# A change to a kernel

A Trainium2 kernel in Tile. Each change is traced through the code before it is run; then its result is given, and at the end why.

## The reference

~~~python
import numpy as np
def setup_inputs():
    batch, n_heads, seq_len, head_dim = 4, 8, 1024, 64
    return {
        "q": np.random.randn(batch, n_heads, seq_len, head_dim).astype(np.float32) * 0.1,
        "k": np.random.randn(batch, n_heads, seq_len, head_dim).astype(np.float32) * 0.1,
        "v": np.random.randn(batch, n_heads, seq_len, head_dim).astype(np.float32) * 0.1,
        "bias": np.random.randn(1, 1, seq_len, seq_len).astype(np.float32) * 0.1,
    }
def reference(q: np.ndarray, k: np.ndarray, v: np.ndarray, bias: np.ndarray) -> np.ndarray:
    head_dim = q.shape[-1]
    scale = 1.0 / np.sqrt(head_dim)
    scores = scale * np.matmul(q, k.transpose(0, 1, 3, 2))
    scores = scores + bias
    scores_max = np.max(scores, axis=-1, keepdims=True)
    attn = np.exp(scores - scores_max) / (np.sum(np.exp(scores - scores_max), axis=-1, keepdims=True) + 1e-8)
    return np.matmul(attn, v).astype(np.float32)
import numpy as _np_drawn
_drawn = setup_inputs
def setup_inputs():
    _np_drawn.random.seed(101306910)
    return _drawn()
~~~

## The kernel

This version passes the check below.

~~~python
from contextlib import ExitStack
import concourse.bass as bass
import concourse.tile as tile
from concourse import mybir
from concourse.masks import make_identity
from concourse._compat import with_exitstack
F32 = mybir.dt.float32
BF = mybir.dt.bfloat16
ACTF = mybir.ActivationFunctionType
ALU = mybir.AluOpType
@with_exitstack
def kernel_body(
    ctx: ExitStack,
    tc: tile.TileContext,
    q: bass.AP,
    k: bass.AP,
    v: bass.AP,
    bias: bass.AP,
    out: bass.AP,
):
    nc = tc.nc
    B, H, S, D = q.shape
    P = 128
    NCH = S // P
    D1 = D + 1
    NP = B * H // 2
    scale = 1.0 / (D ** 0.5)
    HQ = S // 2
    QC = NCH // 2
    qf = q.rearrange("b (g t) (p c) d -> (b g) p t (c d)", t=2, p=P)
    kf = k.rearrange("b (g t) (p c) d -> (b g) p t (c d)", t=2, p=P)
    vf = v.rearrange("b (g t) (p c) d -> (b g) p t c d", t=2, p=P)
    of = out.rearrange("b h (p c) d -> (b h) p c d", p=P)
    bf_ = bias.rearrange("a b (p c) k -> p (a b c) k", p=P)
    consts = ctx.enter_context(tc.tile_pool(name="consts", bufs=1))
    raw = ctx.enter_context(tc.tile_pool(name="raw", bufs=3))
    kvp = ctx.enter_context(tc.tile_pool(name="kvp", bufs=3))
    ep = ctx.enter_context(tc.tile_pool(name="ep", bufs=12))
    op = ctx.enter_context(tc.tile_pool(name="op", bufs=2))
    small = ctx.enter_context(tc.tile_pool(name="small", bufs=4))
    ps_s = ctx.enter_context(tc.tile_pool(name="ps_s", bufs=2, space=bass.MemoryType.PSUM))
    ps_x = ctx.enter_context(tc.tile_pool(name="ps_x", bufs=1, space=bass.MemoryType.PSUM))
    ident = consts.tile([P, P], BF)
    warm = consts.tile([P, 1], F32)
    btraw = consts.tile([P, NCH, S], BF)
    eb = consts.tile([P, 2, NCH, HQ], BF)
    mask = consts.tile([P, 2, HQ], BF)
    vall = consts.tile([P, 2 * NP, NCH, D1], BF)
    k0f = consts.tile([P, 2, QC, D], F32)
    q0f = [consts.tile([P, QC, D], F32, name=f"q0f{t}") for t in range(2)]
    zeros = consts.tile([P, HQ], BF)
    raws = {}
    trs = {}
    def load_qk(pr):
        qr = raw.tile([P, 2, NCH, D], BF, name="qr")
        kr = raw.tile([P, 2, NCH, D], BF, name="kr")
        nc.gpsimd.dma_start(out=kr.rearrange("p t c d -> p t (c d)"), in_=kf[pr])
        nc.gpsimd.dma_start(out=qr.rearrange("p t c d -> p t (c d)"), in_=qf[pr])
        raws[pr] = (qr, kr)
    def load_v(pr):
        for t in range(2):
            nc.gpsimd.dma_start(out=vall[:, 2 * pr + t, :, :D], in_=vf[pr, :, t])
    def transpose_pe(pr, which, half, tag):
        src = raws[pr][which]
        px = ps_x.tile([P, QC, P], BF, tag=tag, name="px")
        for c in range(QC):
            for t in range(2):
                nc.tensor.transpose(px[t * D:(t + 1) * D, c, :], src[:, t, half * QC + c, :], ident[:])
        if (pr, which) not in trs:
            trs[(pr, which)] = (kvp.tile([P, NCH, P], BF, name="kT") if which else
                                kvp.tile([P, 2, NCH * P], BF, name="qT"))
        dst = trs[(pr, which)]
        def copy():
            if which == 0:
                nc.vector.tensor_tensor(dst[:, :, half * HQ:(half + 1) * HQ],
                                        px.rearrange("p c q -> p (c q)").unsqueeze(1).to_broadcast([P, 2, HQ]),
                                        mask[:], op=ALU.mult)
            else:
                nc.vector.tensor_copy(dst[:, half * QC:(half + 1) * QC, :], px[:])
        return copy
    banks = [(pr, h, qh, kc) for pr in range(NP) for qh in range(2) for kc in range(NCH) for h in range(2)]
    NB = len(banks)
    slots = [[0], [1, 2]] + [list(range(i, min(i + 3, NB))) for i in range(3, NB, 3)]
    NS = len(slots)
    ET = 6
    etiles = {}
    def e_at(b, n):
        if b // ET not in etiles:
            etiles[b // ET] = ep.tile([P, ET, HQ], BF, name="E")
        return etiles[b // ET][:, b % ET:b % ET + n, :]
    def s_slot(g):
        ps = ps_s.tile([P, 3, HQ], F32, tag="s", name="ps")
        sl = slots[g]
        n = len(sl)
        for j, b in enumerate(sl):
            pr, h, qh, kc = banks[b]
            qT, kT = trs[(pr, 0)], trs[(pr, 1)]
            nc.tensor.matmul(ps[:, j, :], kT[:, kc, :], qT[:, h, qh * HQ:(qh + 1) * HQ],
                             start=True, stop=True)
        nc.scalar.activation(e_at(sl[0], n), ps[:, :n, :], ACTF.Exp, scale=scale)
    def b_slot(qh, k0):
        ps = ps_s.tile([P, 3, 2 * HQ], BF, tag="s", name="pb").rearrange("p b (j q) -> p (b j) q", j=2)
        for j in range(4):
            for i in range(QC):
                nc.tensor.transpose(ps[:, j, i * P:(i + 1) * P],
                                    btraw[:, qh * QC + i, :].rearrange("p (kp kc) -> p kc kp", kc=NCH)[:, k0 + j, :],
                                    ident[:])
        nc.scalar.activation(eb[:, qh, k0:k0 + 4, :], ps[:, :4, :], ACTF.Exp)
    def mul_pair(b, n=2):
        pr, h, qh, kc = banks[b]
        e = e_at(b, n)
        nc.vector.tensor_tensor(e, e, eb[:, qh, kc:kc + 1, :].to_broadcast([P, n, HQ]), op=ALU.mult)
    oalls = {}
    po = {}
    def av_bank(b):
        pr, h, qh, kc = banks[b]
        if kc == 0:
            po[h] = ps_x.tile([P, QC, D1], F32, tag="xa" if h == 0 else "xb", name="po")
        acc = po[h]
        e = e_at(b, 1)
        for i in range(QC):
            nc.tensor.matmul(acc[:, i, :], e[:, 0, i * P:(i + 1) * P], vall[:, 2 * pr + h, kc, :],
                             start=(kc == 0 and i == 0), stop=(kc == NCH - 1), skip_group_check=True)
        if kc < NCH - 1:
            return None
        def evac():
            if qh == 0:
                oalls[h] = op.tile([P, NCH, D], F32, tag=f"o{h}", name="oall")
            oall = oalls[h]
            rs = small.tile([P, QC, 1], F32, name="rs")
            nc.vector.reciprocal(rs[:], acc[:, :, D:D1])
            nc.vector.tensor_tensor(oall[:, qh * QC:(qh + 1) * QC, :], acc[:, :, :D],
                                    rs[:].to_broadcast([P, QC, D]), op=ALU.mult)
            if qh == 1:
                nc.sync.dma_start(out=of[2 * pr + h], in_=oall[:])
        return evac
    av_order = []
    for u in range(0, NB, 16):
        av_order += [u + 2 * i for i in range(8)] + [u + 2 * i + 1 for i in range(8)]
    with tc.manual_schedule():
        nc.sync.dma_start(out=k0f[:, :, :2].rearrange("p t c d -> p t (c d)"), in_=kf[0][:, :, :2 * D])
        nc.scalar.dma_start(out=q0f[0].rearrange("p c d -> p (c d)"), in_=qf[0][:, 0, :QC * D])
        nc.sync.dma_start(out=q0f[1].rearrange("p c d -> p (c d)"), in_=qf[0][:, 1, :QC * D])
        nc.sync.dma_start(out=k0f[:, :, 2:].rearrange("p t c d -> p t (c d)"), in_=kf[0][:, :, 2 * D:QC * D])
        nc.vector.memset(warm[:], 0.0)
        nc.vector.memset(zeros[:], 0.0)
        nc.scalar.activation(warm[:], warm[:], ACTF.Exp)
        make_identity(nc, ident[:])
        qr0 = raw.tile([P, 2, NCH, D], BF, name="qr")
        kr0 = raw.tile([P, 2, NCH, D], BF, name="kr")
        raws[0] = (qr0, kr0)
        kT0 = kvp.tile([P, NCH, P], BF, name="kT")
        qT0 = kvp.tile([P, 2, NCH * P], BF, name="qT")
        trs[(0, 0)], trs[(0, 1)] = qT0, kT0
        nc.gpsimd.dma_start(out=kr0[:, :, QC:, :].rearrange("p t c d -> p t (c d)"), in_=kf[0][:, :, QC * D:])
        nc.gpsimd.dma_start(out=qr0[:, :, QC:, :].rearrange("p t c d -> p t (c d)"), in_=qf[0][:, :, QC * D:])
        nc.gpsimd.dma_start(out=btraw[:, :QC, :], in_=bf_[:, :QC, :])
        for t in range(2):
            nc.vector.memset(qT0[t * D:(t + 1) * D, 1 - t, :HQ], 0.0)
            for u in range(2):
                nc.vector.memset(mask[t * D:(t + 1) * D, u, :], 1.0 if t == u else 0.0)
        load_v(0)
        load_qk(1)
        nc.gpsimd.dma_start(out=btraw[:, QC:, :], in_=bf_[:, QC:, :])
        load_v(1)
        load_qk(2)
        wm = ps_s.tile([P, 3, HQ], F32, tag="s", name="wm")
        for i in range(8):
            nc.tensor.matmul(wm[:, i % 3, :], zeros[:, :P], zeros[:], start=True, stop=True)
        def k_first(c0, cast, copy):
            cs = slice(c0, c0 + 2)
            cast(kr0[:, :, cs, :], k0f[:, :, cs, :])
            px = ps_x.tile([P, 2, P], BF, tag="xb", name="px")
            for c in range(2):
                for t in range(2):
                    nc.tensor.transpose(px[t * D:(t + 1) * D, c, :], kr0[:, t, c0 + c, :], ident[:])
            copy(kT0[:, cs, :], px[:])
        def q_first(t, copy):
            nc.vector.tensor_copy(qr0[:, t, :QC, :], q0f[t][:])
            px = ps_x.tile([P, QC, P], BF, tag="xa", name="px")
            for c in range(QC):
                nc.tensor.transpose(px[t * D:(t + 1) * D, c, :], qr0[:, t, c, :], ident[:])
            copy(qT0[t * D:(t + 1) * D, t, :HQ], px[t * D:(t + 1) * D, :, :].rearrange("p c q -> p (c q)"))
        k_first(0, nc.scalar.copy, nc.scalar.copy)
        q_first(0, nc.vector.tensor_copy)
        s_slot(0)
        q_first(1, nc.vector.tensor_copy)
        s_slot(1)
        k_first(2, nc.vector.tensor_copy, nc.vector.tensor_copy)
        nc.vector.memset(vall[:, :, :, D:D1], 1.0)
        order = [("S", g) for g in range(2, NS)]
        for at, x in ((5, (0, 0)), (7, (0, 4)), (11, (1, 0)), (13, (1, 4))):
            order.insert(at, ("B",) + x)
        early = {0: [(0, 1, 1, "xb")], 3: [(0, 0, 1, "xa")], 6: [(1, 1, 0, "xb")], 7: [(1, 0, 0, "xa")],
                 8: [(1, 1, 1, "xb")], 9: [(1, 0, 1, "xa")]}
        mul_done = {}
        eb_have = set()
        mul_next = 0
        exp_b = 3
        av_next = 0
        pend_t = []
        for pr in range(2, NP):
            at = (pr - 2) * 32
            pend_t += [(pr, 0, 0, at + 8), (pr, 1, 0, at + 16), (pr, 1, 1, at + 24), (pr, 0, 1, at + 32)]
        LAG = 3
        def muls(n):
            nonlocal mul_next
            while n and mul_next < NB:
                pr, h, qh, kc = banks[mul_next]
                w = 2
                if mul_next + w > exp_b or (qh, kc) not in eb_have:
                    break
                mul_pair(mul_next, w)
                for b in range(mul_next, mul_next + w):
                    mul_done[b] = step
                mul_next += w
                n -= 1
        t_free = [0, 0]
        t_wait = None
        for step, item in enumerate(order):
            if item[0] == "S":
                g = item[1]
                s_slot(g)
                new_b = slots[g][-1] + 1
            else:
                b_slot(item[1], item[2])
                new_b = exp_b
            late = []
            for piece in early.get(step, []):
                late.append(transpose_pe(*piece))
            if step == 10:
                load_qk(3)
            quota = 4 if (exp_b - av_next) > 18 else 3
            if t_wait is not None and step >= t_wait:
                pr, which, half, at = pend_t.pop(0)
                h = (at // 8 - 1) % 2
                late.append(transpose_pe(pr, which, half, "xb" if h else "xa"))
                t_wait = None
                t_free[h] = step + 2
                quota = 3
                if which == 0 and half == 1:
                    if pr + 2 < NP:
                        load_qk(pr + 2)
                    load_v(pr)
            n_av = 0
            while quota and av_next < NB:
                b = av_order[av_next]
                if mul_done.get(b, 10 ** 9) > step - LAG:
                    break
                if banks[b][3] == 0 and step + (n_av >= 2) < t_free[banks[b][1]]:
                    break
                e = av_bank(b)
                if e:
                    late.append(e)
                av_next += 1
                quota -= 1
                n_av += 1
                if pend_t and av_next == pend_t[0][3]:
                    t_wait = step + 1
            for f in late:
                f()
            muls(3)
            exp_b = new_b
            if item[0] == "B":
                for kc in range(4):
                    eb_have.add((item[1], item[2] + kc))
        while av_next < NB:
            muls(1)
            b = av_order[av_next]
            while mul_next <= b:
                muls(1)
            e = av_bank(b)
            if e:
                e()
            av_next += 1
_INS = ['q', 'k', 'v', 'bias']
_OUTS = [((4, 8, 1024, 64), 'float32')]
def kernel(**inputs):
    import numpy as _np
    import concourse.bacc as _bacc
    import concourse.tile as _tile
    from concourse import mybir as _mybir
    from concourse.bass_utils import run_bass_kernel_spmd as _run
    nc = _bacc.Bacc("TRN2", target_bir_lowering=False, num_devices=1)
    arrays, args = {}, []
    for name in _INS:
        a = _np.ascontiguousarray(inputs[name])
        if a.dtype.kind in "iu":
            a = a.astype(_np.int64)
        arrays[f"in_{name}_dram"] = a
        args.append(nc.dram_tensor(f"in_{name}_dram", a.shape, _mybir.dt.from_np(a.dtype), kind="ExternalInput").ap())
    for i, (shape, dtype) in enumerate(_OUTS):
        dt = _mybir.dt.from_np(_np.dtype(dtype))
        args.append(nc.dram_tensor(f"out_{i}_dram", shape, dt, kind="ExternalOutput").ap())
    with _tile.TileContext(nc) as tc:
        kernel_body(tc, *args)
    r = _run(nc, [arrays], core_ids=[0])
    got = tuple(r.results[0][f"out_{i}_dram"] for i in range(len(_OUTS)))
    return got[0]
~~~

## The check

Each version is built for the chip and then run in the instruction-level simulator with its race detector on. The run must end, and the outputs must be finite and agree with the reference within bounds. A version can fail by a data race, a semaphore race, a deadlock, NaN or inf, wrong values, a read of memory that it has not written, or a refusal by the build. The simulator fills memory that was never written with NaN and refuses most reads of bytes that still belong to an earlier tile. Tile gives a tile its slot at its first write; tiles of one tag take their slots in the order in which the code first writes them, while other ready work may be reordered; a deadlock over slots is found when the kernel is built.

## Change 1, to the kernel above

~~~diff
--- before.py
+++ after.py
@@ -88,34 +88,38 @@
         if b // ET not in etiles:
             etiles[b // ET] = ep.tile([P, ET, HQ], BF, name="E")
         return etiles[b // ET][:, b % ET:b % ET + n, :]
-    def s_slot(g):
+    open_ps = {}
+    def s_fill(g):
         ps = ps_s.tile([P, 3, HQ], F32, tag="s", name="ps")
-        sl = slots[g]
-        n = len(sl)
-        for j, b in enumerate(sl):
+        open_ps[("S", g)] = ps
+        for j, b in enumerate(slots[g]):
             pr, h, qh, kc = banks[b]
             qT, kT = trs[(pr, 0)], trs[(pr, 1)]
             nc.tensor.matmul(ps[:, j, :], kT[:, kc, :], qT[:, h, qh * HQ:(qh + 1) * HQ],
                              start=True, stop=True)
-        nc.scalar.activation(e_at(sl[0], n), ps[:, :n, :], ACTF.Exp, scale=scale)
-    def b_slot(qh, k0):
+    def s_exp(g):
+        n = len(slots[g])
+        nc.scalar.activation(e_at(slots[g][0], n), open_ps.pop(("S", g))[:, :n, :], ACTF.Exp, scale=scale)
+    def b_fill(qh, k0):
         ps = ps_s.tile([P, 3, 2 * HQ], BF, tag="s", name="pb").rearrange("p b (j q) -> p (b j) q", j=2)
+        open_ps[("B", qh, k0)] = ps
         for j in range(4):
             for i in range(QC):
                 nc.tensor.transpose(ps[:, j, i * P:(i + 1) * P],
                                     btraw[:, qh * QC + i, :].rearrange("p (kp kc) -> p kc kp", kc=NCH)[:, k0 + j, :],
                                     ident[:])
-        nc.scalar.activation(eb[:, qh, k0:k0 + 4, :], ps[:, :4, :], ACTF.Exp)
+    def b_exp(qh, k0):
+        nc.scalar.activation(eb[:, qh, k0:k0 + 4, :], open_ps.pop(("B", qh, k0))[:, :4, :], ACTF.Exp)
     def mul_pair(b, n=2):
         pr, h, qh, kc = banks[b]
         e = e_at(b, n)
         nc.vector.tensor_tensor(e, e, eb[:, qh, kc:kc + 1, :].to_broadcast([P, n, HQ]), op=ALU.mult)
     oalls = {}
     po = {}
-    def av_bank(b):
+    def av_bank(b, tag):
         pr, h, qh, kc = banks[b]
         if kc == 0:
-            po[h] = ps_x.tile([P, QC, D1], F32, tag="xa" if h == 0 else "xb", name="po")
+            po[h] = ps_x.tile([P, QC, D1], F32, tag=tag, name="po")
         acc = po[h]
         e = e_at(b, 1)
         for i in range(QC):
@@ -134,9 +138,6 @@
             if qh == 1:
                 nc.sync.dma_start(out=of[2 * pr + h], in_=oall[:])
         return evac
-    av_order = []
-    for u in range(0, NB, 16):
-        av_order += [u + 2 * i for i in range(8)] + [u + 2 * i + 1 for i in range(8)]
     with tc.manual_schedule():
         nc.sync.dma_start(out=k0f[:, :, :2].rearrange("p t c d -> p t (c d)"), in_=kf[0][:, :, :2 * D])
         nc.scalar.dma_start(out=q0f[0].rearrange("p c d -> p (c d)"), in_=qf[0][:, 0, :QC * D])
@@ -159,6 +160,7 @@
             nc.vector.memset(qT0[t * D:(t + 1) * D, 1 - t, :HQ], 0.0)
             for u in range(2):
                 nc.vector.memset(mask[t * D:(t + 1) * D, u, :], 1.0 if t == u else 0.0)
+        nc.vector.memset(vall[:, :, :, D:D1], 1.0)
         load_v(0)
         load_qk(1)
         nc.gpsimd.dma_start(out=btraw[:, QC:, :], in_=bf_[:, QC:, :])
@@ -183,96 +185,208 @@
             copy(qT0[t * D:(t + 1) * D, t, :HQ], px[t * D:(t + 1) * D, :, :].rearrange("p c q -> p (c q)"))
         k_first(0, nc.scalar.copy, nc.scalar.copy)
         q_first(0, nc.vector.tensor_copy)
-        s_slot(0)
+        s_fill(0)
+        s_exp(0)
         q_first(1, nc.vector.tensor_copy)
-        s_slot(1)
+        s_fill(1)
+        s_exp(1)
         k_first(2, nc.vector.tensor_copy, nc.vector.tensor_copy)
-        nc.vector.memset(vall[:, :, :, D:D1], 1.0)
+        EXP, EXP0, QK, AV, TP = 427, 45, 216, 170, 350
+        MUL, COPYQ, COPYK, EVAC, SEM = 600, 650, 420, 620, 80
         order = [("S", g) for g in range(2, NS)]
         for at, x in ((5, (0, 0)), (7, (0, 4)), (11, (1, 0)), (13, (1, 4))):
             order.insert(at, ("B",) + x)
-        early = {0: [(0, 1, 1, "xb")], 3: [(0, 0, 1, "xa")], 6: [(1, 1, 0, "xb")], 7: [(1, 0, 0, "xa")],
-                 8: [(1, 1, 1, "xb")], 9: [(1, 0, 1, "xa")]}
-        mul_done = {}
-        eb_have = set()
+        NO = len(order)
+        T0 = 9000.0
+        t_act, t_pe, t_dve = T0 + 900, T0, T0
+        filled = []
+        act_end = []
+        x_free = {"xa": T0, "xb": T0}
+        x_unit = {}
+        bias_at = [13500, 22000]
+        raw_at = {0: 7000, 1: 17500, 2: 27500}
+        pieces = [(0, 1, 1), (0, 0, 1)]
+        for pr in range(1, NP):
+            pieces += [(pr, 1, 0), (pr, 0, 0), (pr, 1, 1), (pr, 0, 1)]
+        piece_end = {(0, 1, 0): T0, (0, 0, 0): T0}
+        eb_at = {}
+        exp_at = {0: T0 + 400, 1: T0 + 900, 2: T0 + 900}
+        mul_at = {}
         mul_next = 0
-        exp_b = 3
+        av_order = []
+        for u in range(0, NB, 16):
+            av_order += [u + 2 * i for i in range(8)] + [u + 2 * i + 1 for i in range(8)]
         av_next = 0
-        pend_t = []
-        for pr in range(2, NP):
-            at = (pr - 2) * 32
-            pend_t += [(pr, 0, 0, at + 8), (pr, 1, 0, at + 16), (pr, 1, 1, at + 24), (pr, 0, 1, at + 32)]
-        LAG = 3
-        def muls(n):
+        dve_q = []
+        def cost_act(i):
+            item = order[i]
+            return EXP0 + EXP * (len(slots[item[1]]) if item[0] == "S" else 4)
+        def act_end_of(i):
+            if i < 0:
+                return T0
+            if i < len(act_end):
+                return act_end[i]
+            return max(t_act, filled[i] + SEM if i < len(filled) else 0) + sum(
+                cost_act(j) for j in range(len(act_end), i + 1))
+        def pe_fill():
+            i = len(filled)
+            if i >= NO or i - 2 >= len(act_end):
+                return None
+            ready = act_end_of(i - 2) + SEM
+            item = order[i]
+            if item[0] == "S":
+                for b in slots[item[1]]:
+                    pr, h, qh, kc = banks[b]
+                    for key in ((pr, 1, kc // QC), (pr, 0, qh)):
+                        if key not in piece_end:
+                            return None
+                        ready = max(ready, piece_end[key] + SEM)
+                cost = QK * len(slots[item[1]])
+            else:
+                ready = max(ready, bias_at[item[1]])
+                cost = 2 * TP + 250
+            def emit(t):
+                if item[0] == "S":
+                    s_fill(item[1])
+                else:
+                    b_fill(item[1], item[2])
+                filled.append(t + cost)
+            return ready, cost, emit
+        def pe_piece():
+            if not pieces:
+                return None
+            pr, which, half = pieces[0]
+            if pr not in raw_at or pr not in raws:
+                return None
+            i = min(len(filled), NO - 1)
+            while order[i][0] != "S":
+                i -= 1
+            at = slots[order[i][1]][0]
+            if at < (pr - 2) * 32 + 8:
+                return None
+            left = NCH - av_next % NCH
+            busy = x_unit.get(av_next // NCH) if av_next % NCH else None
+            tags = sorted((x_free[x], x) for x in x_free if x != busy)
+            if busy and left < 4 and at < pr * 32 - 16:
+                return None
+            if not busy and av_next and at < pr * 32 - 16 and tags[0][0] + SEM < t_pe and len(tags) > 1 and tags[1][0] > t_pe:
+                return None
+            free, tag = tags[0]
+            ready = max(free + SEM, raw_at[pr])
+            def emit(t):
+                pieces.pop(0)
+                copy = transpose_pe(pr, which, half, tag)
+                cost = COPYK if which else COPYQ
+                x_free[tag] = 1e12
+                def run(t2):
+                    copy()
+                    x_free[tag] = t2 + cost
+                    piece_end[(pr, which, half)] = t2 + cost
+                    if which == 0 and half == 1 and pr + 3 < NP:
+                        load_qk(pr + 3)
+                        raw_at[pr + 3] = t2 + 7000
+                        load_v(pr + 2)
+                dve_q.append((t + TP + SEM, 0, cost, run))
+            return ready, TP, emit
+        def pe_av():
+            if av_next >= NB:
+                return None
+            b = av_order[av_next]
+            if b not in mul_at:
+                return None
+            ready = mul_at[b] + SEM
+            u = av_next // NCH
+            if av_next % NCH == 0:
+                free, tag = min((x_free[x], x) for x in x_free)
+                ready = max(ready, free + SEM)
+            else:
+                tag = x_unit[u]
+            def emit(t):
+                nonlocal av_next
+                x_unit[u] = tag
+                x_free[tag] = 1e12
+                evac = av_bank(b, tag)
+                av_next += 1
+                if evac:
+                    def run(t2):
+                        evac()
+                        x_free[tag] = t2 + EVAC
+                    dve_q.append((t + AV + SEM, 1, EVAC, run))
+            return ready, AV, emit
+        def pe_pick():
+            f = pe_fill()
+            best = None
+            i = len(filled)
+            if f and f[0] <= t_pe:
+                return (max(t_pe, f[0]),) + f[1:]
+            limit = 1e12
+            if f:
+                limit = max(f[0], act_end_of(i - 1) - f[1] - 100)
+            elif i < NO:
+                limit = max(act_end_of(i - 2) + SEM, act_end_of(i - 1) - 750)
+            for c in (pe_piece(), pe_av()):
+                if c is None:
+                    continue
+                start = max(t_pe, c[0])
+                if start + c[1] > limit:
+                    continue
+                if best is None or start < best[0]:
+                    best = (start,) + c[1:]
+            if f and (best is None or f[0] <= best[0]):
+                best = (max(t_pe, f[0]),) + f[1:]
+            return best
+        def dve_pick():
             nonlocal mul_next
-            while n and mul_next < NB:
+            c = list(dve_q)
+            if mul_next < NB:
                 pr, h, qh, kc = banks[mul_next]
-                w = 2
-                if mul_next + w > exp_b or (qh, kc) not in eb_have:
-                    break
-                mul_pair(mul_next, w)
-                for b in range(mul_next, mul_next + w):
-                    mul_done[b] = step
-                mul_next += w
-                n -= 1
-        t_free = [0, 0]
-        t_wait = None
-        for step, item in enumerate(order):
-            if item[0] == "S":
-                g = item[1]
-                s_slot(g)
-                new_b = slots[g][-1] + 1
+                if mul_next + 1 in exp_at and (qh, kc) in eb_at:
+                    b = mul_next
+                    def run(t):
+                        nonlocal mul_next
+                        mul_pair(b)
+                        mul_at[b] = mul_at[b + 1] = t + MUL
+                        mul_next += 2
+                    c.append((max(exp_at[b + 1], eb_at[(qh, kc)]) + SEM, 2, MUL, run))
+            if not c:
+                return None
+            return min(c, key=lambda x: (max(x[0], t_dve + 100), x[1]))
+        def act_pick():
+            i = len(act_end)
+            if i >= len(filled):
+                return None
+            return max(t_act, filled[i] + SEM), cost_act(i), i
+        while len(act_end) < NO or av_next < NB or dve_q:
+            c = []
+            a, d, p = act_pick(), dve_pick(), pe_pick()
+            if a:
+                c.append((a[0], 0))
+            if d:
+                c.append((max(t_dve, d[0]), 1))
+            if p:
+                c.append((p[0], 2))
+            t, who = min(c)
+            if who == 0:
+                i = a[2]
+                item = order[i]
+                t_act = t + a[1]
+                act_end.append(t_act)
+                if item[0] == "S":
+                    s_exp(item[1])
+                    for b in slots[item[1]]:
+                        exp_at[b] = t_act
+                else:
+                    b_exp(item[1], item[2])
+                    for kc in range(4):
+                        eb_at[(item[1], item[2] + kc)] = t_act
+            elif who == 1:
+                if d in dve_q:
+                    dve_q.remove(d)
+                t_dve = t + d[2]
+                d[3](t)
             else:
-                b_slot(item[1], item[2])
-                new_b = exp_b
-            late = []
-            for piece in early.get(step, []):
-                late.append(transpose_pe(*piece))
-            if step == 10:
-                load_qk(3)
-            quota = 4 if (exp_b - av_next) > 18 else 3
-            if t_wait is not None and step >= t_wait:
-                pr, which, half, at = pend_t.pop(0)
-                h = (at // 8 - 1) % 2
-                late.append(transpose_pe(pr, which, half, "xb" if h else "xa"))
-                t_wait = None
-                t_free[h] = step + 2
-                quota = 3
-                if which == 0 and half == 1:
-                    if pr + 2 < NP:
-                        load_qk(pr + 2)
-                    load_v(pr)
-            n_av = 0
-            while quota and av_next < NB:
-                b = av_order[av_next]
-                if mul_done.get(b, 10 ** 9) > step - LAG:
-                    break
-                if banks[b][3] == 0 and step + (n_av >= 2) < t_free[banks[b][1]]:
-                    break
-                e = av_bank(b)
-                if e:
-                    late.append(e)
-                av_next += 1
-                quota -= 1
-                n_av += 1
-                if pend_t and av_next == pend_t[0][3]:
-                    t_wait = step + 1
-            for f in late:
-                f()
-            muls(3)
-            exp_b = new_b
-            if item[0] == "B":
-                for kc in range(4):
-                    eb_have.add((item[1], item[2] + kc))
-        while av_next < NB:
-            muls(1)
-            b = av_order[av_next]
-            while mul_next <= b:
-                muls(1)
-            e = av_bank(b)
-            if e:
-                e()
-            av_next += 1
+                t_pe = t + p[1]
+                p[2](t)
 _INS = ['q', 'k', 'v', 'bias']
 _OUTS = [((4, 8, 1024, 64), 'float32')]
 def kernel(**inputs):
~~~

### Trace

1. The hunks in order.
 - `s_slot` and `b_slot` are split into `s_fill`/`s_exp` and `b_fill`/`b_exp`, joined by the dictionary `open_ps`. Tag "s" in `ps_s`, 2 buffers.
 - `av_bank(b, tag)` now takes its PSUM tag, "xa" or "xb", from the caller.
 - `av_order` moves lower down with the same contents.
 - The memset of `vall[:, :, :, D:D1]` moves ahead of `load_v(0)`.
 - The opening calls become `s_fill`/`s_exp` pairs.
 - The fixed step loop becomes a Python model of PE, ACT and DVE times that decides the emission order. It also decides when `load_qk`, `load_v`, the transposes, the copies, the multiplies and the evacuations are written.

2. PSUM slots of tag "s". Can a third score tile be written before the first has its exp in the program? `pe_fill` returns None when `i - 2 >= len(act_end)`, so fill 2 needs exp 0 emitted and fill 50 needs exp 48. The opening emits fill 0, exp 0, fill 1, exp 1. `act_pick` takes `i = len(act_end)`, so exps follow fill order, and `open_ps.pop` finds its key. Space: 3 banks times 2, plus "xa" and "xb" at one bank each, makes 8 banks, as before.

3. Tags "xa" and "xb", one buffer each. Picking a tag sets `x_free[tag] = 1e12` until the copy or evacuation is emitted and gives it a finite time. A unit of eight AV banks keeps `x_unit[u]`, and `pe_piece` leaves out `busy`. A candidate starting at 1e12 is dropped in `pe_pick`, since its start plus cost is over `limit`, and the pending DVE entry, whose time is finite, comes first. So the old tile's last reader is always emitted before the next tile's first write. `po[h]` is replaced only when the next unit of the same head begins, and `evac` holds its own `acc`.

4. The first trips of the model. Order index 0 is banks 3 to 5, needing pieces (0,1,0) and (0,0,0), both in `piece_end`. It starts at about 9080 and costs 648, so `t_pe` is 9728. Index 1 is banks 6 to 8; bank 8 has kc = 4 and needs (0,1,1), so `pe_fill` gives None. The limit is about 11226 - 750 = 10476. The piece starts at 9728 and ends at 10078, inside the limit, so it is emitted. Its DVE copy follows and fill 1 opens. No empty candidate list appears here.

5. Raw tiles, 3 buffers. `load_qk(1)` and `load_qk(2)` are in the opening. The copy of piece (pr,0,1) emits `load_qk(pr + 3)`. It reuses the slots of pair pr, whose four transposes are all emitted by then, since (pr,0,1) is the last piece of each pair. For pr = 0 it loads pair 3; for pr = 12 it loads pair 15. All sixteen pairs get q and k.

6. kT/qT, 3 buffers. Pair pr reuses pair pr-3. A piece needs `at >= (pr - 2) * 32 + 8`; for pair 3 that is bank 40, so banks 0 to 31 of pair 0 are filled already. For pair 15 it is bank 424, and pair 12 ends at bank 415. Closed.

7. E tiles, 12 buffers of 6 banks. Exps are not gated on `av_next`, so could AV fall 66 banks behind? Per bank ACT takes 427 + 15 = 442. PE takes 216 + 170 + 1400/32 = 430. DVE takes 300 + 620/8 + 2140/32, about 445. `pe_pick` fills the gap between fills: a fill ending at 728 after an exp end leaves AVs at 728, 898, 1068 and 1238, then the next fill at about 1408. DVE lags about 3 per bank, some 1.5 us over 512 banks, a few banks, plus a starting lag from the bias. That stays well below 66. It is an estimate, not an exact run, so a small doubt remains.

8. The moved memset of `vall[..., D:D1]`. It writes column 64 of every head and chunk. The V DMAs write columns 0 to 63 (`:D`). The bytes are disjoint, and AV reads both, which Tile orders. Moving it does no harm. It also writes none of columns 0 to 63.

9. Who writes V for each pair? The opening has `load_v(0)` and `load_v(1)`. The only other call is in `pe_piece`'s `run`:
 `if which == 0 and half == 1 and pr + 3 < NP:` then `load_qk(pr + 3)`, `raw_at[...]`, `load_v(pr + 2)`.
 NP = 4 * 8 / 2 = 16. For pr = 0 the call is `load_v(2)`; for pr = 6, `load_v(8)`; for pr = 12, 15 < 16 holds and the call is `load_v(14)`. For pr = 13, 16 < 16 is false, so `load_v(15)` is not called. Pairs 14 and 15 fail too.
 The removed code had `load_v(pr)` outside its `if pr + 2 < NP`, so it reached pair 15. The new guard suits `load_qk` but cuts the V load one pair short.

10. Is pair 15 read? `av_order` covers all NB = 512 banks, and the loop runs `while ... av_next < NB`. Banks 480 to 511 have pr = 15, and `av_bank` reads `vall[:, 2 * pr + h, kc, :]`, heads 30 and 31, all 65 columns. Column 64 is 1.0 from the memset; columns 0 to 63 have no writer. `vall` lives in `consts` with one buffer, so no earlier tile used its bytes. The tile itself has its slot from the memset and the other loads, so it is a partly written tile, and its unwritten part holds the NaN fill.

11. The consequence. The matmul of finite E weights with NaN columns gives NaN in `acc[:, :, :D]` of both heads. The reciprocal reads column 64, which is finite, and the `tensor_tensor` multiply gives NaN in `oall`, stored to `of[30]` and `of[31]`. This holds on every schedule.

12. Weighing. The missing `load_v(15)` is certain. The E-pool lag is only possible, and the estimate speaks against it. The bytes belong to no other tile, so the refusal over another tile's data does not apply; the fault should show as NaN from the fill, in the last pair's AV product. An unwritten-read report is the nearest alternative name for the same fault. The forecast is NaN.

Verdict before the run: it produces NaN or inf (chance of passing: 3 in 100).

### Result

The version read memory that it had not written, or went out of bounds.

~~~text
RuntimeError: Attempt to read data for sbuf tensor vall_84 (id: 11) accessed memory that's partially uninitialized
~~~

## Trying a fix

Step 9 of the trace found it: `vall_84` is `vall`, and its uninitialized part is columns 0 to 63 of heads 30 and 31, since `load_v(15)` is never called. The repair must give `load_v(pr + 2)` its own bound, `pr + 2 < NP`, leaving the `load_qk` guard as it is.

~~~diff
--- before.py
+++ after.py
@@ -283,8 +283,10 @@
                     x_free[tag] = t2 + cost
                     piece_end[(pr, which, half)] = t2 + cost
-                    if which == 0 and half == 1 and pr + 3 < NP:
-                        load_qk(pr + 3)
-                        raw_at[pr + 3] = t2 + 7000
-                        load_v(pr + 2)
+                    if which == 0 and half == 1:
+                        if pr + 3 < NP:
+                            load_qk(pr + 3)
+                            raw_at[pr + 3] = t2 + 7000
+                        if pr + 2 < NP:
+                            load_v(pr + 2)
                 dve_q.append((t + TP + SEM, 0, cost, run))
             return ready, TP, emit
~~~

Pairs 0 and 1 load V in the opening, and pr = 0 to 13 now load pairs 2 to 15, each once. The load of pair 15 is written with the copy of piece (13, 0, 1), before the AV matmuls that read it. No tile or slot is added, and the modelled times are unchanged. The build already got past the E slots. What remains is a later fault hidden by the aborted run, which seems unlikely. Chance of passing: 94 in 100.

The patched version passed the check.

The run confirms that calling `load_v(15)` removes the refused read and that the outputs agree with the reference; the patched version was not run on a chip. The patch cures the fault: it adds one call of `load_v`, which is two DMAs, and no order beyond what Tile derives from them. Nothing of the modelled emission order is given up.

## Why change 1 failed

The deciding rule is the check's: a byte of a tile that no instruction has written may not be read by a matmul. Before the change, `load_v(pr)` ran for every pair from 2 to 15, because only `load_qk(pr + 2)` stood under the bound.

A chip would be harmed too: the failing code never brings pair 15's V in, so those two heads would be computed from whatever SBUF held (not run).

The trace in hindsight. The cause was right, but the forecast of how it shows was not: the simulator refused the read of `vall` before any NaN was reported in an output. Steps 9 and 10 decided it, and their counts hold.

Step 12, "The forecast is NaN", is false: the result is a read of partially uninitialized memory, which that step named only as "the nearest alternative name". Step 11, which has NaN reach `oall` and be stored to `of[30]` and `of[31]`, did not come about in this run either: the read of `vall` was refused first.

Step 7, "DVE lags about 3 per bank, some 1.5 us over 512 banks", is rounded up: 300 + 77.5 + 66.875 = 444.375 against 442 gives 2.375 per bank, about 1.2 us. Its conclusion on the E pool was an estimate. The patched version keeps the same pool and gating and builds, which settles the doubt over a deadlock on E slots.

To carry over. When a change merges loads with different look-ahead distances under one bound, list the last index each load reaches and compare it with the last index read. If the uncovered part is an unwritten piece of a tile that a matmul reads, as here, expect this simulator to refuse the read before a NaN can reach an output.
